# A change to a kernel

A Trainium2 kernel in raw Bass. Each change is traced through the code before it is run; then its result is given, and at the end why.

## The inputs

From the reference program:

~~~python
D_MODEL = 2048
BATCH = 1
SEQ = 256
DEPTH = 2
ATTN_WIDTH = D_MODEL // 2
ATTN_HEAD_DIM = 128
N_ATTN_HEADS = ATTN_WIDTH // ATTN_HEAD_DIM
MOBA_BLOCK = 256
MOBA_TOPK = 3
MOBA_Q_CHUNK = 16
ROPE_THETA = 10000.0
SSM_WIDTH = D_MODEL
SSM_HEAD_DIM = 64
N_SSM_HEADS = SSM_WIDTH // SSM_HEAD_DIM
SSM_GROUPS = 8
SSM_STATE = 128
SSM_CONV = 4
SSD_CHUNK = 256
DT_MIN = 1e-3
DT_MAX = 1e-1
MIX_WIDTH = ATTN_WIDTH + SSM_WIDTH
XBC_WIDTH = SSM_WIDTH + 2 * SSM_GROUPS * SSM_STATE
IN_SIZES = (ATTN_WIDTH, ATTN_WIDTH, ATTN_WIDTH, SSM_WIDTH, XBC_WIDTH, N_SSM_HEADS)
IN_WIDTH = sum(IN_SIZES)
IN_OFFSETS = tuple(int(o) for o in np.cumsum(IN_SIZES)[:-1])
D_FF = ((8 * D_MODEL // 3 + 255) // 256) * 256
FFN_CONV = 3
NORM_EPS = 1e-6
NEG_INF = -1e30
kernel_name = 'hymba_moba_ssd_convffn'
_drawn_inputs = setup_inputs
def setup_inputs(seed: int = 0) -> dict:
    key = jax.random.key(seed)
    ks = jax.random.split(key, 17)
    f32 = jnp.float32
    def nrm(k, shape, scale):
        return jax.random.normal(k, shape, f32) * scale
    def gain(k, shape):
        return 1.0 + 0.02 * jax.random.normal(k, shape, f32)
    dt0 = jnp.exp(jax.random.uniform(ks[6], (DEPTH, N_SSM_HEADS), f32, math.log(DT_MIN), math.log(DT_MAX)))
    return {
        'x': nrm(ks[0], (BATCH, SEQ, D_MODEL), 1.0),
        'ln1': gain(ks[1], (DEPTH, D_MODEL)),
        'w_in': nrm(ks[2], (DEPTH, D_MODEL, IN_WIDTH), D_MODEL ** -0.5),
        'attn_norm': gain(ks[3], (DEPTH, ATTN_WIDTH)),
        'ssm_conv_w': nrm(ks[4], (DEPTH, SSM_CONV, XBC_WIDTH), SSM_CONV ** -0.5),
        'ssm_conv_b': nrm(ks[5], (DEPTH, XBC_WIDTH), 0.02),
        'dt_bias': dt0 + jnp.log(-jnp.expm1(-dt0)),
        'a_log': jnp.log(jax.random.uniform(ks[7], (DEPTH, N_SSM_HEADS), f32, 1.0, 16.0)),
        'd_skip': gain(ks[8], (DEPTH, N_SSM_HEADS)),
        'ssm_norm': gain(ks[9], (DEPTH, SSM_WIDTH)),
        'w_out': nrm(ks[10], (DEPTH, MIX_WIDTH, D_MODEL), MIX_WIDTH ** -0.5),
        'ln2': gain(ks[11], (DEPTH, D_MODEL)),
        'w_up': nrm(ks[12], (DEPTH, D_MODEL, 2 * D_FF), D_MODEL ** -0.5),
        'ffn_conv_w': nrm(ks[13], (DEPTH, FFN_CONV, 2 * D_FF), FFN_CONV ** -0.5),
        'ffn_conv_b': nrm(ks[14], (DEPTH, 2 * D_FF), 0.02),
        'w_down': nrm(ks[15], (DEPTH, D_FF, D_MODEL), D_FF ** -0.5),
        'final_norm': gain(ks[16], (D_MODEL,)),
    }
def setup_inputs(seed=0):
    import zlib
    import numpy as np
    out = dict(_drawn_inputs(seed))
    spreads = {}
    factors = {'attn_norm': 4.356,
     'd_skip': 5.955,
     'ssm_norm': 3.217,
     'ln2': 3.516,
     'ffn_conv_b': 3.444,
     'final_norm': 2.903}
    for name, (base, spread) in spreads.items():
        noise = np.random.default_rng([zlib.crc32(name.encode()), seed]).standard_normal(out[name].shape)
        drawn = base * np.exp(spread * noise) if base else spread * noise
        out[name] = jnp.asarray(drawn.astype(out[name].dtype))
    for name, factor in factors.items():
        out[name] = (out[name] * factor).astype(out[name].dtype)
    return out
~~~

## The kernel

This version passes the check below. Parts that the changes do not touch are left out, as marked.

~~~python
from contextlib import ExitStack
import numpy as np
import concourse.bass as bass
from concourse import mybir
F32 = mybir.dt.float32
F32R = mybir.dt.float32r
ALU = mybir.AluOpType
ACT = mybir.ActivationFunctionType
AX_X = mybir.AxisListType.X
P = 128
LAYERS = 2
D = 2048
T = 256
TT = T // P
KD = D // P
HEADS = 8
GROUPS = 8
SSM_HEADS = 32
HD = 64
FF = 5632
KF = FF // P
# ... lines 22 to 27 left out
TRI = 3 * P
IN_TILES = 3 * HEADS + 6 * GROUPS
CH_IN, CH_OUT, CH_UP = IN_TILES * KD // CK, KD * KM // CK, 2 * KF * KD // CK
CT_DOWN = -(-KF // CK)
# ... lines 32 to 37 stand in the diff
R_DOWN = R_UP + CH_UP // RING
R_LAYER = R_DOWN + CH_DOWN // RING
T_A, T_S, T_OUT = 0, 3 * HEADS, IN_TILES
# ... lines 41 to 47 stand in the diff
TAPS = 12 * GROUPS + 4 * KF
TANHS = 6 * GROUPS + KF
C_SW = 0
# ... lines 51 to 55 left out
C_VB = C_VW + 3 * KF
C_LN1 = C_VB + KF
# ... lines 58 to 60 left out
C_DS = C_SN + 2 * GROUPS
C_LAYER = C_DS + 2 * GROUPS
# ... lines 63 to 69 stand in the diff
        def sem(name):
            return ctx.enter_context(nc.semaphore(name))
        X = sb("X", [KD, T])
        H = sb("H", [KD, 2, T], F32R)
# ... lines 74 to 76 left out
        CON = sb("CON", [CONST_COLS])
        PRM = sb("PRM", [PRM_COLS])
# ... lines 79 to 85 left out
        DG = sb("DG", [TT, P])
        VS = sb("VS", [TT])
        VAR = sb("VAR", [TT])
        RS = sb("RS", [TT])
        RSN = sb("RSN", [TT])
# ... lines 91 to 96 stand in the diff
        SINR = sb("SINR", [T], at=mix)
        O = sb("O", [HEADS, T], at=mix)
        BT = sb("BT", [T], at=mix)
        CT = sb("CT", [T], at=mix)
        XS = sb("XS", [2, T], at=mix)
        ACM = sb("ACM", [TT, SSM_HEADS], at=mix)
        ACF = sb("ACF", [T], at=mix)
        DT = sb("DT", [TT, SSM_HEADS], at=mix)
        AT = sb("AT", [TT, SSM_HEADS], at=mix)
        DW = sb("DW", [8, TT * SSM_HEADS], at=mix)
# ... lines 107 to 109 left out
        WDL = sb("WDL", [KD, SSM_HEADS], F32R, a1)
# ... lines 111 to 122 left out
        PR = sb("PR", [TRI], at=a3)
        PT = sb("PT", [TRI], at=a3)
        VTM = sb("VTM", [TT, P], at=a3)
# ... lines 126 to 135 stand in the diff
        NM = sb("NM", [TT], at=a2)
        RSUM = sb("RSUM", [TT], at=a2)
# ... lines 138 to 145 left out
        TP = bank("TP")
        PB = bank("PB")
        OB = bank("OB")
# ... lines 149 to 155 stand in the diff
        rates_ready = sem("decay_rates_ready")
        s_wdt = sem("dt_weights_loaded")
        landed = [sem(f"chunk_landed{j}") for j in range(RING)]
        hi_done = [sem(f"chunk_hi{j}") for j in range(RING)]
# ... lines 160 to 165 stand in the diff
        h_ready = sem("h_ready")
# ... lines 167 to 189 left out
        dt_v = sem("dt_vector_step")
        dt_a = sem("dt_scalar_step")
        acs_done = sem("decays_cumulated")
# ... lines 193 to 196 left out
        cb_done = sem("cb_done")
# ... lines 198 to 205 stand in the diff
        y_done = sem("ssd_out")
# ... lines 207 to 215 left out
        ident = CON[:, K_ID:K_ID + P]
        smask = CON[:, K_SM:K_SM + TRI]
        tri = CON[:, K_SM:K_SM + P]
        ones = CON[:, K_SM + P:K_SM + 2 * P]
        amask = CON[:, K_AM:K_AM + TRI]
        cos = CON[:, K_COS:K_COS + T]
        sin = CON[:, K_SIN:K_SIN + T]
        def col(L, first, i=0):
# ... lines 224 to 247 stand in the diff
                    for j in range(RING):
                        load(L * R_LAYER + R_OUT + i, j, w_out[L * CH_OUT + i * RING + j])
# ... lines 250 to 259 left out
            for q in range(4):
                sp.wait_ge(out_ready, 4 * q + 4)
                sp.dma_start(out[:, 4 * q:4 * q + 4], X[:, 4 * q:4 * q + 4]).then_inc(stored, 16)
            sp.wait_ge(stored, 64)
        @block.gpsimd
# ... lines 265 to 301 stand in the diff
        @block.tensor
        def _(pe):
# ... lines 304 to 312 stand in the diff
                for k in range(nk):
                    hi, lo = rhs(k)
# ... lines 315 to 317 left out
                    mm = pe.matmul(bank_[:, 0:T], wlo[j][:, w], hi, start=False, stop=(last and k == nk - 1))
                mm.then_inc(used[j], 1)
            def rhs_of(A, k0):
                return lambda k: (A[:, k0 + k, 0, :], A[:, k0 + k, 1, :])
            def tile(r0, n, t, b, side=None):
                pe.wait_ge(acc_read, t + 1)
                chunk(r0, n, rhs_of(H, 0), acc[b], True, False)
                if side is not None:
                    side()
                chunk(r0, n + 1, rhs_of(H, CK), acc[b], False, True)
# ... lines 328 to 334 left out
            def spread_rstd(c):
                pe.wait_ge(diag_ready, c + 1)
                pe.matmul(BC[:, 0:T], ones, DG[:].rearrange("p t m -> p (t m)"), start=True, stop=True)\
                    .then_inc(bc_ready, 1)
            def scores(u, c):
                pe.wait_ge(qk_ready, u * 2 + 2)
                pe.matmul(SC[:, 0:P], QR[:, c, 0:P], KR[:, c, 0:P], start=True, stop=True)
                pe.matmul(SC[:, P:TRI], QR[:, c, P:T], KR[:, c, :], start=True, stop=True)\
                    .then_inc(scores_ready, 1)
# ... lines 344 to 351 left out
            def weigh(u):
                pe.wait_ge(turned_copied, u * 2 + 2)
                pe.matmul(OB[:, 0:T], VTM[:, 0, :], PT[:, 0:T], start=True, stop=False)
                pe.matmul(OB[:, P:T], VTM[:, 1, :], PT[:, T:TRI], start=False, stop=True)\
                    .then_inc(o_done, 1)
            def sum_head(L, h, c):
                sum_squares(L * Q_LAYER + Q_ATT + h, c, SS_ATT + 2 * h)
# ... lines 359 to 365 stand in the diff
                        pe.matmul(o, lo, WDH[:, k, :], start=False, stop=False)
                        mm = pe.matmul(o, hi, WDL[:, k, :], start=False, stop=(k == KD - 1))
# ... lines 368 to 380 stand in the diff
                pe.matmul(SC[:, 0:T], BT[:, 0:P], CT[:, :], start=True, stop=True)
                pe.matmul(SC[:, T:TRI], BT[:, P:T], CT[:, P:T], start=True, stop=True).then_inc(cb_done, 1)
            def turn_x(Gi, j):
                pe.wait_ge(xbc_ready, Gi * 4 + 3 + j)
                if j:
                    pe.wait_ge(xd_ready, Gi * 2 + j)
# ... lines 387 to 471 stand in the diff
                banks = [SC, TP] if odd else acc
                for c in range(3):
                    for mm in range(2):
                        if c == 0:
                            pe.wait_ge(acc_read, t0 + mm + 1 - (2 if odd is not None and q is None else 0))
# ... lines 477 to 506 left out
                def side():
                    for p in range(2):
                        sum_squares(q0 + KD - 2 + p, p, 2 * (KD - 2 + p))
                    pe.wait_ge(h_ready, L * (2 * KD) + 2 * KD)
# ... lines 511 to 517 left out
            def w_down_stage(L):
# ... lines 519 to 526 left out
                with pe.Fori(0, KD // 2 - 1) as i:
                    tile_down(r0 + i * 3, 6, t0 + i * 2 + 1, 1)
                    sum_squares(q0 + i * 2, 0, i * 4)
                    tile_down(r0 + i * 3, 12, t0 + i * 2 + 2, 0)
# ... lines 531 to 561 stand in the diff
                act.wait_ge(used[j], r + 1)
                act.activation(whi[j][:, 0:size], raw[j][:, 0:size], ACT.Copy).then_inc(hi_done[j], 1)
            def residual(m, p, q, hn, gain, t=None):
# ... lines 565 to 572 left out
            def exps(u):
                act.wait_ge(nmax_ready, u + 1)
                act.activation(PR[:, 0:P], SCS[:, 0:P], ACT.Exp, bias=NM[:, 0:1], accum_out=RSUM[:, 0:1])
                act.activation(PR[:, P:TRI], SCS[:, P:TRI], ACT.Exp, bias=NM[:, 1:2],
                               accum_out=RSUM[:, 1:2]).then_inc(exp_done, 1)
            def copy_turned(u):
                act.wait_ge(turned, u + 1)
                act.activation(VTM[:].rearrange("p t m -> p (t m)"), TP[:, 0:T], ACT.Copy).then_inc(turned_copied, 1)
                act.activation(PT[:], PB[:, 0:TRI], ACT.Copy).then_inc(turned_copied, 1)
            def keep_head(L, h, u, c):
                act.wait_ge(o_done, u + 1)
                act.activation(O[:, bass.ds(h, 1), :] if not isinstance(h, int) else O[:, h, :], OB[:, 0:T], ACT.Copy)
                q = L * Q_LAYER + Q_ATT + h
                act.wait_ge(sq_used, q + 1)
                act.activation(SQ[:, c, :], OB[:, 0:T], ACT.Square).then_inc(sq_ready, 1)
# ... lines 588 to 591 left out
            def conv_start(L, cb, t, p, w, b):
                act.wait_ge(acc_read, t + 3)
                act.activation(CV[:, p, :], XP[:, p, 3:3 + T], ACT.Identity, scale=w, bias=b).then_inc(conv_base, 1)
            def tanh_of(p, taps=None, t=None):
                if taps is not None:
                    act.wait_ge(conv_tap, taps)
                if t is not None:
                    act.wait_ge(acc_read, t + 3)
                act.activation(TH[:, p, :], CV[:, p, :], ACT.Tanh).then_inc(tanh_done, 1)
# ... lines 601 to 608 stand in the diff
                act.wait_ge(sq_used, q + 1)
                act.activation(SQ[:, j, :], GY[:, j, :], ACT.Square).then_inc(sq_ready, 1)
            def split_wdt(L):
                act.wait_ge(s_wdt, L * 16 + 16)
                act.activation(WDH[:].rearrange("p k c -> p (k c)"), WDT[:].rearrange("p k c -> p (k c)"),
                               ACT.Copy).then_inc(wdt_hi, 1)
            def softplus_exp(L):
                act.wait_ge(dt_v, L * DT_V + DT_ABS)
                act.activation(DW[:, 2, :], DW[:, 1, :], ACT.Exp, scale=-1.0).then_inc(dt_a, 1)
                act.wait_ge(dt_a, L * 2 + 1)
                act.activation(DW[:, 3, :], DW[:, 2, :], ACT.Ln, bias=1.0).then_inc(dt_a, 1)
            def head_pair(L, i, first):
                r0, u = L * R_LAYER + R_A + i * 3, L * HEADS + i * 2
                for n in range(6):
# ... lines 623 to 636 stand in the diff
                lay = L * CONVS + g * 4
                taps = L * TAPS + g * 12
                def conv(i):
                    conv_start(L, lay + i, t0 + i, i % 2, col(L, C_SW + 3 * 4 * GROUPS, g * 4 + i),
                               col(L, C_SB, g * 4 + i))
                u7 = L * HEADS + HEADS - 1
# ... lines 643 to 649 left out
                if not first:
                    square_group(L, g - 1, Gi - 1, 0)
# ... lines 652 to 680 stand in the diff
                hi(r0, 12)
# ... lines 682 to 746 left out
            def w_down_stage(L):
# ... lines 748 to 760 left out
                with act.Fori(0, KD // 2 - 1) as i:
                    tile_down(r0 + i * 3, 6, i * 2)
# ... lines 763 to 778 stand in the diff
# ... lines 779 to 782 left out
        def _(dve):
            dve.sem_inc(acc_read, 2)
            for j in range(RING):
# ... lines 786 to 795 stand in the diff
                dve.tensor_tensor(wlo[j][:, 0:size], raw[j][:, 0:size], whi[j][:, 0:size].bitcast(F32),
                                  ALU.subtract).then_inc(lo_done[j], 1)
# ... lines 798 to 845 left out
            def normalise(u):
# ... lines 847 to 850 left out
                dve.tensor_scalar(PR[:, P:TRI], PR[:, P:TRI], RI[:, 1:2], None, ALU.mult).then_inc(probs_ready, 1)
# ... lines 852 to 854 left out
            def mix_lo(n, k, j):
                dve.wait_ge(mix_hi, n + 1)
                dve.tensor_tensor(part(M, k, 1), S2[:, j, :], part(M, k, 0).bitcast(F32),
# ... lines 858 to 880 stand in the diff
            def x_times_dt(Gi, g, j):
                dve.wait_ge(xt_done, Gi * 2 + j + 1)
                for hp in range(2):
                    d = DT[:, :, bass.ds(g * 4 + 2 * j + hp, 1)].broadcast_to([P, TT, HD])
                    ins = dve.tensor_tensor(
                        XD[:, j, :, hp * HD:hp * HD + HD],
                        TP[:, j * T:j * T + T].rearrange("p (t m) -> p t m", t=TT)[:, :, hp * HD:hp * HD + HD],
                        d, ALU.mult)
                ins.then_inc(xd_ready, 1)
            def add_skip(L, Gi, g, j):
                dve.wait_ge(y_done, Gi * 4 + 6)
                dve.scalar_tensor_tensor(Y[:, j, :], XS[:, j, :], col(L, C_DS, g * 2 + j),
                                         OB[:, j * T:j * T + T], ALU.mult, ALU.add).then_inc(y_ready, 1)
# ... lines 894 to 900 left out
            def wdt_low(L):
                dve.wait_ge(wdt_hi, L + 1)
                dve.tensor_tensor(WDL[:].rearrange("p k c -> p (k c)"), WDT[:].rearrange("p k c -> p (k c)"),
                                  WDH[:].rearrange("p k c -> p (k c)").bitcast(F32), ALU.subtract)\
                    .then_inc(wdt_ready, 1)
            def dt_steps(L):
                done = [0]
                def step(ins):
                    done[0] += 1
                    ins.then_inc(dt_v, 1)
                    dve.wait_ge(dt_v, L * DT_V + done[0])
                return step, done
            u_, ab, ex, ln, w1, rc, kh, lw = (DW[:, i, :] for i in range(8))
            def dt_first(L, step, done):
# ... lines 915 to 921 stand in the diff
            def dt_second(L, step, done):
# ... lines 923 to 932 left out
                for t in range(TT):
                    step(dve.tensor_tensor(AT[:, t, :], DT[:, t, :], ALG[:, bass.ds(L, 1), :], ALU.mult))
# ... lines 935 to 946 stand in the diff
                    c = 1 - n // 3
# ... lines 948 to 954 stand in the diff
# ... lines 955 to 970 left out
            def group(L, g, first):
                Gi = L * GROUPS + g
                r0, t0 = L * R_LAYER + R_S + g * 3, L * T_LAYER + T_S + g * 6
                taps, th = L * TAPS + g * 12, L * TANHS + g * 6
                u7 = L * HEADS + HEADS - 1
                def conv(i, dst, between=None):
# ... lines 977 to 979 left out
# ... lines 980 to 990 stand in the diff
                    dve.tensor_tensor(VT[:, 1, :], acc[1][:, 0:T], RB[:], ALU.mult).then_inc(acc_read, 1)
# ... lines 992 to 997 left out
                else:
# ... lines 999 to 1004 left out
# ... lines 1005 to 1048 stand in the diff
                g, Gi = GROUPS - 1, L * GROUPS + GROUPS - 1
# ... lines 1050 to 1119 left out
            def w_down_stage(L):
# ... lines 1121 to 1134 left out
                with dve.Fori(0, KD // 2 - 1) as i:
                    tile_down(r0 + i * 3, 6, i * 2, 0)
# ... lines 1137 to 1153 stand in the diff
                w_out_stage(L)
# ... lines 1155 to 1168 stand in the diff
           ln2, w_up, ffn_conv_w, ffn_conv_b, w_down, final_norm):
# ... lines 1170 to 1172 left out
    L = LAYERS
# ... lines 1174 to 1194 left out
    taps = [cols(a(ssm_conv_w)[:, k], s_order) for k in range(4)]
# ... lines 1196 to 1201 left out
    prm = np.concatenate([layer[i] for i in range(L)] + [a(final_norm).reshape(KD, P).T], axis=1)
# ... lines 1203 to 1209 left out
    consts = np.concatenate([np.eye(P, dtype=np.float32), le, one, le, block, zero, block,
                             np.concatenate([cs, cs]), np.concatenate([sn, -sn])], axis=1)
    nc = bacc.Bacc("TRN2", target_bir_lowering=False, num_devices=1)
    arrays = {
        "x": a(x)[0].T.reshape(KD, P, T).transpose(1, 0, 2), "consts": consts, "prm": prm,
        "dtb": a(dt_bias).reshape(-1), "alog": a(a_log).reshape(-1),
        "w_in": wi, "w_dt": wd, "w_out": wo, "w_up": wu, "w_down": wn,
# ... lines 1217 to 1222 stand in the diff
    got = r.results[0]["out"]
    return np.ascontiguousarray(got.transpose(1, 0, 2).reshape(D, T).T)[None]
~~~

## The check

Each version is built for the chip and then run in the instruction-level simulator with its race detector on. The run must end, and the outputs must be finite and agree with the reference within bounds. A version can fail by a data race, a semaphore race, a deadlock, NaN or inf, wrong values, a read of memory that it has not written, or a refusal by the build. The simulator fills memory that was never written with NaN and refuses most reads of bytes that still belong to an earlier tile.

## Change 1, to the kernel above

~~~diff
--- before.py
+++ after.py
@@ -32,6 +32,7 @@
 CH_DOWN = KD * CT_DOWN
 LAST_K = KF - CK * (CT_DOWN - 1)
 R_A = 0
+R_DT = 2
 R_S = 3 * HEADS * KD // CK // RING
 R_OUT = CH_IN // RING
 R_UP = R_OUT + CH_OUT // RING
@@ -41,7 +42,7 @@
 T_UP = T_OUT + KD
 T_DOWN = T_UP + 2 * KF
 T_LAYER = T_DOWN + KD
-Q_ATT, Q_SSM, Q_MID, Q_END = KD, KD + HEADS, KD + HEADS + 2 * GROUPS, 2 * KD + HEADS + 2 * GROUPS
+Q_ATT, Q_SSM, Q_MID, Q_END = 1, 1 + HEADS, 1 + HEADS + 2 * GROUPS, 1 + KD + HEADS + 2 * GROUPS
 Q_LAYER = 2 * KD + HEADS + 2 * GROUPS
 CHAINS = 3 + GROUPS
 CONVS = 4 * GROUPS + 2 * KF
@@ -63,7 +64,7 @@
 PRM_COLS = LAYERS * C_LAYER + KD
 K_ID, K_SM, K_AM, K_COS, K_SIN = 0, P, P + TRI, P + 2 * TRI, P + 2 * TRI + T
 CONST_COLS = K_SIN + T
-def hymba_trunk(nc, x, consts, prm, dtb, alog, w_in, w_dt, w_out, w_up, w_down, out):
+def hymba_trunk(nc, x, consts, prm, dtb, alog, w_in, w_dt, w_out, w_up, w_down, rows, out):
     with ExitStack() as ctx:
         def sb(name, shape, dt=F32, at=ctx):
             return at.enter_context(nc.sbuf_tensor(name, [P] + shape, dt))
@@ -91,6 +92,9 @@
         NEGHALF = sb("NEGHALF", [TT])
         DTB = sb("DTB", [LAYERS, SSM_HEADS])
         ALG = sb("ALG", [LAYERS, SSM_HEADS])
+        start = ExitStack()
+        XSQ = sb("XSQ", [KD, T], at=start)
+        start.close()
         mix = ExitStack()
         M = sb("M", [KM, 2, T], F32R, mix)
         COSR = sb("COSR", [T], at=mix)
@@ -126,10 +130,9 @@
         a3.close()
         a4 = ExitStack()
         CBM = sb("CBM", [TRI], at=a4)
-        SEG = sb("SEG", [2, TRI], at=a4)
+        ACB = sb("ACB", [4, T], at=a4)
         DE = sb("DE", [2, TRI], at=a4)
-        MT = sb("MT", [2, TRI], at=a4)
-        SEL = sb("SEL", [2, T], at=a4)
+        MT = sb("MT", [4, TRI], at=a4)
         XD = sb("XD", [2, TT, P], at=a4)
         a4.close()
         MX = sb("MX", [TT], at=a2)
@@ -149,7 +152,8 @@
         SS = bank("SS")
         BC = bank("BC")
         SS_ATT, SS_SSM = 2 * KD, 2 * KD + 2 * HEADS
-        s_x = sem("x_loaded")
+        s_x = [sem(f"x_loaded{i}") for i in range(4)]
+        s_prm = sem("parameters_loaded")
         s_const = sem("constants_loaded")
         pads_ready = sem("pads_ready")
         halved = sem("parameters_halved")
@@ -160,6 +164,8 @@
         lo_done = [sem(f"chunk_split{j}") for j in range(RING)]
         used = [sem(f"chunk_used{j}") for j in range(RING)]
         acc_read = sem("acc_read")
+        xsq_act = sem("x_squares_first_half")
+        xsq_pool = sem("x_squares_second_half")
         sq_ready = sem("square_ready")
         sq_used = sem("square_summed")
         h_hi = sem("h_hi")
@@ -198,8 +204,9 @@
         cbm_ready = sem("cb_masked")
         xt_done = sem("x_turned")
         xd_ready = sem("xdt_ready")
-        sel_ready = sem("decay_row_ready")
-        spread = sem("decay_row_spread")
+        acf_ready = sem("decay_rows_ready")
+        rows_kept = sem("decay_rows_kept")
+        rows_back = sem("decay_rows_in_all_partitions")
         seg_ready = sem("segment_ready")
         decay_ready = sem("decay_ready")
         mt_ready = sem("masked_decay_ready")
@@ -224,24 +231,26 @@
             return PRM[:, bass.ds(L * C_LAYER + first + i, 1)]
         def down_size(n):
             return LAST_K * P if n % CT_DOWN == CT_DOWN - 1 else CW
+        rows_of = rows.rearrange("(l g) (r t) -> l (g r) t", l=LAYERS, t=T)
         block = ctx.enter_context(nc.Block())
         @block.sync
         def _(sp):
-            sp.dma_start(X[:], x).then_inc(s_x, 16)
+            sp.dma_start(PRM[:], prm).then_inc(s_prm, 16)
+            for i in range(4):
+                sp.dma_start(X[:, 4 * i:4 * i + 4], x[:, 4 * i:4 * i + 4]).then_inc(s_x[i], 16)
             sp.dma_start(CON[:], consts).then_inc(s_const, 16)
-            sp.dma_start(PRM[:], prm).then_inc(s_const, 16)
             sp.dma_start(DTB[:].rearrange("p a b -> p (a b)"), dtb.partition_broadcast(P)).then_inc(s_const, 16)
             sp.dma_start(ALG[:].rearrange("p a b -> p (a b)"), alog.partition_broadcast(P)).then_inc(s_const, 16)
             def load(r, j, src, size=CW):
                 sp.wait_ge(lo_done[j], r + 1)
                 sp.dma_start(raw[j][:, 0:size], src).then_inc(landed[j], 16)
             with sp.Fori(0, LAYERS) as L:
-                with sp.Fori(0, R_S) as i:
+                with sp.Fori(0, R_DT) as i:
                     for j in range(RING):
                         load(L * R_LAYER + i, j, w_in[L * CH_IN + i * RING + j])
                 sp.wait_ge(h_ready, L * (2 * KD) + KD)
                 sp.dma_start(WDT[:].rearrange("p k c -> p (k c)"), w_dt[L]).then_inc(s_wdt, 16)
-                with sp.Fori(R_S, R_OUT) as i:
+                with sp.Fori(R_DT, R_OUT) as i:
                     for j in range(RING):
                         load(L * R_LAYER + i, j, w_in[L * CH_IN + i * RING + j])
                 with sp.Fori(0, CH_OUT // RING) as i:
@@ -265,37 +274,24 @@
         def _(pool):
             pool.memset(NEGHALF[:], -0.5).then_inc(pads_ready, 1)
             pool.memset(XP[:], 0.0).then_inc(pads_ready, 1)
-            pool.sem_inc(mt_ready, 2)
             pool.wait_ge(pads_ready, 2)
-            pool.wait_ge(s_const, 64)
             def rstd(c):
                 pool.wait_ge(var_ready, c + 1)
                 pool.tensor_tensor(RS[:], VAR[:], NEGHALF[:], ALU.pow).then_inc(rstd_ready, 1)
-            def select(L, Gi, g, r):
-                u = Gi * 4 + r
-                pool.wait_ge(spread, u + 1)
-                pool.tensor_tensor(SEL[0:32, r % 2, :], ACF[0:32, :],
-                                   CON[0:32, bass.ds(g * 4 + r, 1)].broadcast_to([32, T]), ALU.mult)\
-                    .then_inc(sel_ready, 1)
-            def decay_times_cb(Gi, r):
-                u = Gi * 4 + r
-                if r == 0:
-                    pool.wait_ge(cbm_ready, Gi + 1)
-                pool.wait_ge(decay_ready, u + 3)
-                pool.wait_ge(y_done, u + 1)
-                pool.tensor_tensor(MT[:, r % 2, :], CBM[:], DE[:, r % 2, :], ALU.mult).then_inc(mt_ready, 1)
+            for i in range(2, 4):
+                pool.wait_ge(s_x[i], 16)
+                pool.tensor_tensor(XSQ[:, 4 * i:4 * i + 4], X[:, 4 * i:4 * i + 4], X[:, 4 * i:4 * i + 4],
+                                   ALU.mult).then_inc(xsq_pool, 1)
             with pool.Fori(0, LAYERS) as L:
                 rstd(L * CHAINS)
+                pool.wait_ge(acf_ready, L + 1)
+                pool.dma_start(rows_of[L], ACF[0:32, :]).then_inc(rows_kept, 16)
                 rstd(L * CHAINS + 1)
                 with pool.Fori(0, GROUPS) as g:
-                    pool.wait_ge(dt_v, L * DT_V + DT_V)
-                    Gi = L * GROUPS + g
-                    for r in range(2):
-                        select(L, Gi, g, r)
-                    for r in range(4):
-                        decay_times_cb(Gi, r)
-                        if r < 2:
-                            select(L, Gi, g, r + 2)
+                    pool.wait_ge(rows_kept, L * 16 + 16)
+                    pool.wait_ge(seg_ready, L * (4 * GROUPS) + g * 4 + 2)
+                    pool.dma_start(ACB[:].rearrange("p r t -> p (r t)"),
+                                   rows[L * GROUPS + g].partition_broadcast(P)).then_inc(rows_back, 16)
                     rstd(L * CHAINS + 2 + g)
                 rstd(L * CHAINS + 2 + GROUPS)
             rstd(LAYERS * CHAINS)
@@ -304,9 +300,7 @@
             pe.sem_inc(sq_used, 2)
             for j in range(RING):
                 pe.sem_inc(used[j], 1)
-            pe.sem_inc(spread, 2)
             pe.sem_inc(y_done, 2)
-            pe.wait_ge(s_const, 64)
             def chunk(r0, n, rhs, bank_, first, last, nk=CK):
                 j, r = n % RING, r0 + n // RING
                 pe.wait_ge(lo_done[j], r + 2)
@@ -359,7 +353,7 @@
             def project_dt(L):
                 pe.wait_ge(wdt_ready, L + 1)
                 for t in range(TT):
-                    o = OB[:, t * SSM_HEADS:(t + 1) * SSM_HEADS]
+                    o = BC[:, T + t * SSM_HEADS:T + (t + 1) * SSM_HEADS]
                     for k in range(KD):
                         hi, lo = (H[:, k, i, t * P:t * P + P] for i in range(2))
                         pe.matmul(o, hi, WDH[:, k, :], start=(k == 0), stop=False)
@@ -368,13 +362,13 @@
                 mm.then_inc(dt_done, 1)
             def cumulate(L):
                 pe.wait_ge(dt_v, L * DT_V + DT_AT)
-                pe.matmul(PB[:, 0:32], tri, AT[:, 0, :], start=True, stop=True)
-                pe.matmul(PB[:, 32:64], ones, AT[:, 0, :], start=True, stop=False)
-                pe.matmul(PB[:, 32:64], tri, AT[:, 1, :], start=False, stop=True).then_inc(acs_done, 1)
+                pe.matmul(BC[:, 0:32], tri, AT[:, 0, :], start=True, stop=True)
+                pe.matmul(BC[:, 32:64], ones, AT[:, 0, :], start=True, stop=False)
+                pe.matmul(BC[:, 32:64], tri, AT[:, 1, :], start=False, stop=True).then_inc(acs_done, 1)
             def turn_decays(L):
-                pe.wait_ge(dt_v, L * DT_V + DT_ACM)
+                pe.wait_ge(dt_v, L * DT_V + DT_V)
                 for t in range(TT):
-                    mm = pe.transpose(PB[0:32, t * P:t * P + P], ACM[:, t, :], ident)
+                    mm = pe.transpose(BC[0:32, t * P:t * P + P], ACM[:, t, :], ident)
                 mm.then_inc(acs_done, 1)
             def c_times_b(Gi):
                 pe.wait_ge(xbc_ready, Gi * 4 + 2)
@@ -387,85 +381,65 @@
                 for t in range(TT):
                     mm = pe.transpose(TP[:, j * T + t * P:j * T + t * P + P], XS[:, j, t * P:t * P + P], ident)
                 mm.then_inc(xt_done, 1)
-            def spread_decays(Gi, r):
-                u = Gi * 4 + r
-                pe.wait_ge(sel_ready, u + 1)
-                if r % 2 == 0:
-                    pe.wait_ge(seg_ready, u + 2)
-                pe.matmul(PB[:, (r % 2) * T:(r % 2) * T + T], ones[0:32, :], SEL[0:32, r % 2, :],
-                          start=True, stop=True).then_inc(spread, 1)
             def ssd_head(Gi, r):
                 u, j, hp = Gi * 4 + r, r // 2, r % 2
                 if hp == 0:
                     pe.wait_ge(xd_ready, Gi * 2 + j + 1)
                     pe.wait_ge(y_ready, Gi * 2 + 2)
-                pe.wait_ge(mt_ready, u + 3)
+                pe.wait_ge(mt_ready, u + 1)
                 rows = slice(hp * HD, hp * HD + HD)
-                pe.matmul(OB[rows, j * T:j * T + T], XD[:, j, 0, rows], MT[:, r % 2, 0:T],
+                pe.matmul(OB[rows, j * T:j * T + T], XD[:, j, 0, rows], MT[:, r, 0:T],
                           start=True, stop=False, skip_group_check=True)
-                pe.matmul(OB[rows, j * T + P:j * T + T], XD[:, j, 1, rows], MT[:, r % 2, T:TRI],
+                pe.matmul(OB[rows, j * T + P:j * T + T], XD[:, j, 1, rows], MT[:, r, T:TRI],
                           start=False, stop=True, skip_group_check=True).then_inc(y_done, 1)
             def sum_group(L, g, j):
                 sum_squares(L * Q_LAYER + Q_SSM + 2 * g + j, j, SS_SSM + 2 * j)
             def head_pair(L, i, first):
                 r0, t0, u = L * R_LAYER + R_A + i * 3, L * T_LAYER + T_A + i * 6, L * HEADS + i * 2
-                def side(n):
+                def before_second():
+                    sum_squares(L * Q_LAYER, 1, 2 * (KD - 1))
+                    pe.wait_ge(h_ready, L * (2 * KD) + KD)
+                def middle(n):
                     c = 1 - n // 3
-                    v = u - 1 if c else u
-                    if c and first:
-                        if n == 2:
-                            scores(u, 0)
-                        return
-                    if n % 3 == 0:
-                        turn(v, c, t0 + (n - 1))
-                    elif n % 3 == 1:
-                        weigh(v)
-                    else:
-                        sum_head(L, i * 2 - 1 if c else i * 2, c)
-                        scores(v + 1, 1 - c)
+                    v = u - 1 if c else u - 0
+                    if (c and first) or n % 3 == 0:
+                        return None
+                    return (lambda: turn(v, c, t0 + (3 * (n // 3) - 1))) if n % 3 == 1 else (lambda: weigh(v))
+                def after(n):
+                    c = 1 - n // 3
+                    if n % 3 == 2:
+                        if not (c and first):
+                            sum_head(L, i * 2 - 1 if c else i * 2, c)
+                        scores(u + n // 3, 1 - c)
                 for n in range(6):
                     if n == 0 and first:
                         pe.wait_ge(h_ready, L * (2 * KD) + CK)
-                        tile(r0, 0, t0, 0, side=lambda: (
-                            sum_squares(L * Q_LAYER + KD - 1, 1, 2 * (KD - 1)),
-                            pe.wait_ge(h_ready, L * (2 * KD) + KD)))
+                        tile(r0, 0, t0, 0, side=before_second)
                         spread_rstd(L * CHAINS)
                     else:
-                        tile(r0, 2 * n, t0 + n, n % 2)
-                    side(n)
+                        tile(r0, 2 * n, t0 + n, n % 2, middle(n))
+                    after(n)
             def group(L, g, first):
                 Gi = L * GROUPS + g
                 r0, t0 = L * R_LAYER + R_S + g * 3, L * T_LAYER + T_S + g * 6
+                u7 = L * HEADS + HEADS - 1
                 tile(r0, 0, t0, 0)
-                if first:
-                    turn(L * HEADS + HEADS - 1, 1, t0 - 1)
-                else:
+                if not first:
                     sum_group(L, g - 1, 0)
                     sum_group(L, g - 1, 1)
-                tile(r0, 2, t0 + 1, 1)
-                if first:
-                    weigh(L * HEADS + HEADS - 1)
+                tile(r0, 2, t0 + 1, 1, (lambda: turn(u7, 1, t0 - 1)) if first else None)
+                if first:
                     cumulate(L)
-                else:
-                    spread_rstd(L * CHAINS + 1 + g)
-                tile(r0, 4, t0 + 2, 0)
+                tile(r0, 4, t0 + 2, 0, (lambda: (weigh(u7), turn_decays(L))) if first else
+                     (lambda: spread_rstd(L * CHAINS + 1 + g)))
                 if first:
                     sum_head(L, HEADS - 1, 1)
-                    turn_decays(L)
-                tile(r0, 6, t0 + 3, 1)
+                tile(r0, 6, t0 + 3, 1, lambda: c_times_b(Gi))
                 if first:
                     spread_rstd(L * CHAINS + 1)
-                c_times_b(Gi)
-                turn_x(Gi, 0)
-                spread_decays(Gi, 0)
-                spread_decays(Gi, 1)
-                tile(r0, 8, t0 + 4, 0)
+                tile(r0, 8, t0 + 4, 0, lambda: turn_x(Gi, 0))
                 turn_x(Gi, 1)
-                ssd_head(Gi, 0)
-                ssd_head(Gi, 1)
-                spread_decays(Gi, 2)
-                spread_decays(Gi, 3)
-                tile(r0, 10, t0 + 5, 1)
+                tile(r0, 10, t0 + 5, 1, lambda: (ssd_head(Gi, 0), ssd_head(Gi, 1)))
                 ssd_head(Gi, 2)
                 ssd_head(Gi, 3)
             def out_group(L, q, t0, r0, n0, odd, side=None):
@@ -531,31 +505,37 @@
                     sum_squares(q0 + i * 2 + 1, 1, i * 4 + 2)
                 tile_down(r0 + (KD // 2 - 1) * 3, 6, t0 + KD - 1, 1)
                 sum_squares(q0 + KD - 2, 0, 2 * (KD - 2))
+            pe.wait_ge(s_const, 48)
+            pe.wait_ge(xsq_act, 2)
+            pe.wait_ge(xsq_pool, 2)
             for m in range(KD - 1):
-                sum_squares(m, m % 2, 2 * m)
+                for t in range(TT):
+                    pe.matmul(SS[:, TT * m + t:TT * m + t + 1], XSQ[:, m, t * P:t * P + P], ones[:, 0:1],
+                              start=True, stop=True, skip_group_check=True)
             with pe.Fori(0, LAYERS) as L:
                 head_pair(L, 0, True)
+                project_dt(L)
                 with pe.Fori(1, HEADS // 2) as i:
                     head_pair(L, i, False)
-                project_dt(L)
                 group(L, 0, True)
                 with pe.Fori(1, GROUPS) as g:
                     group(L, g, False)
                 w_out_stage(L)
                 w_up_stage(L)
                 w_down_stage(L)
-            sum_squares(LAYERS * Q_LAYER + KD - 1, 1, 2 * (KD - 1))
+            sum_squares(LAYERS * Q_LAYER, 1, 2 * (KD - 1))
             spread_rstd(LAYERS * CHAINS)
         @block.scalar
         def _(act):
-            act.sem_inc(decay_ready, 2)
-            act.wait_ge(s_const, 64)
-            for L in range(LAYERS):
+            act.wait_ge(s_prm, 16)
+            def halve_and_rates():
+              for L in range(LAYERS):
                 half = PRM[:, L * C_LAYER:L * C_LAYER + C_HALF]
                 act.activation(half, half, ACT.Copy, scale=0.5).then_inc(halved, 1)
-            act.activation(ALG[:], ALG[:], ACT.Exp).then_inc(halved, 1)
-            act.wait_ge(halved, LAYERS + 1)
-            act.wait_ge(pads_ready, 2)
+              act.wait_ge(s_const, 48)
+              act.activation(ALG[:], ALG[:], ACT.Exp).then_inc(halved, 1)
+              act.wait_ge(halved, LAYERS + 1)
+              act.wait_ge(pads_ready, 2)
             def hi(r0, n, size=CW):
                 j, r = n % RING, r0 + n // RING
                 act.wait_ge(landed[j], r * 16 + 16)
@@ -601,8 +581,7 @@
             def decay(Gi, r):
                 u = Gi * 4 + r
                 act.wait_ge(seg_ready, u + 3)
-                act.wait_ge(mt_ready, u + 1)
-                act.activation(DE[:, r % 2, :], SEG[:, r % 2, :], ACT.Exp).then_inc(decay_ready, 1)
+                act.activation(DE[:, r % 2, :], DE[:, r % 2, :], ACT.Exp).then_inc(decay_ready, 1)
             def square_group(L, g, Gi, j):
                 act.wait_ge(gy_ready, Gi * 2 + j + 1)
                 q = L * Q_LAYER + Q_SSM + 2 * g + j
@@ -623,14 +602,13 @@
                     c = 1 - n // 3
                     v = u - 1 if c else u
                     hi(r0, 2 * n + 2)
-                    if not (c and first):
-                        if n % 3 == 0:
-                            exps(v)
-                        elif n % 3 == 1:
-                            copy_turned(v)
-                        else:
-                            keep_head(L, i * 2 - 1 if c else i * 2, v, c)
+                    if n % 3 == 0 and not (c and first):
+                        exps(v)
                     hi(r0, 2 * n + 3)
+                    if n % 3 == 1 and not (c and first):
+                        copy_turned(v)
+                    if n % 3 == 2 and not (c and first):
+                        keep_head(L, i * 2 - 1 if c else i * 2, v, c)
             def group(L, g, first):
                 Gi = L * GROUPS + g
                 r0, t0 = L * R_LAYER + R_S + g * 3, L * T_LAYER + T_S + g * 6
@@ -652,29 +630,29 @@
                     square_group(L, g - 1, Gi - 1, 1)
                 hi(r0, 4)
                 conv(0)
+                hi(r0, 5)
+                tanh_of(0, taps + 3)
                 if first:
                     copy_turned(u7)
-                tanh_of(0, taps + 3)
-                hi(r0, 5)
                 hi(r0, 6)
                 conv(1)
+                hi(r0, 7)
+                tanh_of(1, taps + 6)
                 if first:
                     keep_head(L, HEADS - 1, u7, 1)
-                tanh_of(1, taps + 6)
-                hi(r0, 7)
-                if not first:
+                else:
                     for j in range(2):
                         mix_tile(L * KM + HEADS + 2 * (g - 1) + j, HEADS + 2 * (g - 1) + j, S2[:, j, :])
                 hi(r0, 8)
                 conv(2)
+                hi(r0, 9)
                 tanh_of(0, taps + 9)
-                hi(r0, 9)
+                decay(Gi, 0)
+                decay(Gi, 1)
                 hi(r0, 10)
                 conv(3)
-                decay(Gi, 0)
+                hi(r0, 11)
                 tanh_of(1, taps + 12)
-                decay(Gi, 1)
-                hi(r0, 11)
                 if first:
                     for k in range(4):
                         mix_tile(L * KM + k, k, S2[:, k % 2, :])
@@ -763,16 +741,25 @@
                     tile_down(r0 + i * 3, 12, i * 2 + 1)
                 tile_down(r0 + (KD // 2 - 1) * 3, 6, KD - 2)
                 residual(KD - 1, 1, q0 + KD - 1, hn + KD - 1, next_gain(KD - 1), t0 + KD - 1)
-            act.wait_ge(s_x, 16)
-            for m in range(KD):
-                residual(m, m % 2, m, m, PRM[:, C_LN1 + m:C_LN1 + m + 1])
+            for i in range(4):
+                act.wait_ge(s_x[i], 16)
+                for m in range(4 * i, 4 * i + 4):
+                    gain = PRM[:, C_LN1 + m:C_LN1 + m + 1]
+                    if m < KD - 1:
+                        act.activation(H[:, m, 0, :], X[:, m, :], ACT.Identity, scale=gain).then_inc(h_hi, 1)
+                    else:
+                        residual(m, 1, 0, m, gain)
+                if i < 2:
+                    act.activation(XSQ[:, 4 * i:4 * i + 4], X[:, 4 * i:4 * i + 4], ACT.Square)\
+                        .then_inc(xsq_act, 1)
             hi(0, 0)
             hi(0, 1)
+            halve_and_rates()
             with act.Fori(0, LAYERS) as L:
                 head_pair(L, 0, True)
+                split_wdt(L)
                 with act.Fori(1, HEADS // 2) as i:
                     head_pair(L, i, False)
-                split_wdt(L)
                 group(L, 0, True)
                 with act.Fori(1, GROUPS) as g:
                     group(L, g, False)
@@ -786,10 +773,13 @@
                 dve.sem_inc(lo_done[j], 1)
             for s in (seg_ready, y_ready):
                 dve.sem_inc(s, 2)
-            dve.wait_ge(pads_ready, 2)
-            dve.wait_ge(halved, LAYERS + 1)
-            dve.tensor_scalar(ALG[:], ALG[:], -1.0, None, ALU.mult).then_inc(rates_ready, 1)
-            dve.wait_ge(rates_ready, 1)
+            dve.wait_ge(s_prm, 16)
+            def rates():
+                dve.wait_ge(s_const, 48)
+                dve.wait_ge(pads_ready, 2)
+                dve.wait_ge(halved, LAYERS + 1)
+                dve.tensor_scalar(ALG[:], ALG[:], -1.0, None, ALU.mult).then_inc(rates_ready, 1)
+                dve.wait_ge(rates_ready, 1)
             def lo(r0, n, size=CW):
                 j, r = n % RING, r0 + n // RING
                 dve.wait_ge(hi_done[j], r + 1)
@@ -858,23 +848,31 @@
                                   ALU.subtract).then_inc(mix_ready, 1)
             def scale_into_pad(b):
                 dve.tensor_tensor(XP[:, b, 3:3 + T], acc[b][:, 0:T], RB[:], ALU.mult).then_inc(acc_read, 1)
-            def tap(p, k, n, w, off):
+            def tap(p, k, n, w, off, meanwhile=None):
                 dve.scalar_tensor_tensor(CV[:, p, :], XP[:, p, off:off + T], w, CV[:, p, :], ALU.mult,
                                          ALU.add).then_inc(conv_tap, 1)
+                if meanwhile is not None:
+                    meanwhile()
                 dve.wait_ge(conv_tap, n + 1)
             def silu_into(dst, p, th, s):
                 dve.wait_ge(tanh_done, th + 1)
                 dve.scalar_tensor_tensor(dst, TH[:, p, :], 1.0, CV[:, p, :], ALU.add, ALU.mult).then_inc(s, 1)
             def segment(Gi, g, r):
+                if r == 0:
+                    dve.wait_ge(rows_back, Gi * 16 + 16)
+                if r >= 2:
+                    dve.wait_ge(mt_ready, Gi * 4 + r - 1)
+                for t in range(TT):
+                    ins = dve.tensor_scalar(DE[:, r % 2, t * T:T + t * P], ACB[:, r, t * P:T],
+                                            ACM[:, t, bass.ds(g * 4 + r, 1)], 0.0, ALU.subtract, ALU.min)
+                ins.then_inc(seg_ready, 1)
+            def masked_decay(Gi, r):
                 u = Gi * 4 + r
-                if r % 2 == 0:
-                    dve.wait_ge(spread, u + 4)
+                if r == 0:
+                    dve.wait_ge(cbm_ready, Gi + 1)
+                    dve.wait_ge(y_done, Gi * 4 + 2)
                 dve.wait_ge(decay_ready, u + 1)
-                b = (r % 2) * T
-                dve.tensor_scalar(SEG[:, r % 2, 0:T], PB[:, b:b + T], ACM[:, 0, bass.ds(g * 4 + r, 1)], 0.0,
-                                  ALU.subtract, ALU.min)
-                dve.tensor_scalar(SEG[:, r % 2, T:TRI], PB[:, b + P:b + T], ACM[:, 1, bass.ds(g * 4 + r, 1)], 0.0,
-                                  ALU.subtract, ALU.min).then_inc(seg_ready, 1)
+                dve.tensor_tensor(MT[:, r, :], DE[:, r % 2, :], CBM[:], ALU.mult).then_inc(mt_ready, 1)
             def mask_cb(Gi):
                 dve.wait_ge(cb_done, Gi + 1)
                 dve.tensor_tensor(CBM[:], SC[:, 0:TRI], smask, ALU.mult).then_inc(cbm_ready, 1)
@@ -915,7 +913,7 @@
                 dve.wait_ge(dt_done, L + 1)
                 for t in range(TT):
                     step(dve.scalar_tensor_tensor(
-                        DW[:, 0, t * 32:t * 32 + 32], OB[:, t * 32:t * 32 + 32], RSN[:, t:t + 1],
+                        DW[:, 0, t * 32:t * 32 + 32], BC[:, T + t * 32:T + t * 32 + 32], RSN[:, t:t + 1],
                         DTB[:, bass.ds(L, 1), :], ALU.mult, ALU.add))
                 step(dve.scalar_tensor_tensor(ab, u_, -1.0, u_, ALU.mult, ALU.max))
                 assert done[0] == DT_ABS
@@ -935,12 +933,11 @@
                 assert done[0] == DT_AT
             def dt_third(L, step, done):
                 dve.wait_ge(acs_done, L * 2 + 1)
-                step(dve.tensor_copy(ACM[:].rearrange("p t h -> p (t h)"), PB[:, 0:64]))
-                assert done[0] == DT_ACM
+                step(dve.tensor_copy(ACM[:].rearrange("p t h -> p (t h)"), BC[:, 0:64]))
+                assert done[0] == DT_V
             def dt_fourth(L, step, done):
                 dve.wait_ge(acs_done, L * 2 + 2)
-                step(dve.tensor_copy(ACF[0:32, :], PB[0:32, 0:T]))
-                assert done[0] == DT_V
+                dve.tensor_copy(ACF[0:32, :], BC[0:32, 0:T]).then_inc(acf_ready, 1)
             def head_pair(L, i, first):
                 r0, t0, u = L * R_LAYER + R_A + i * 3, L * T_LAYER + T_A + i * 6, L * HEADS + i * 2
                 for n in range(6):
@@ -948,7 +945,7 @@
                     v = u - 1 if c else u
                     if n == 0 and first:
                         lo(r0, 2)
-                        variance(L * CHAINS, L * Q_LAYER + KD, 0, KD, D)
+                        variance(L * CHAINS, L * Q_LAYER + 1, 0, KD, D)
                         diagonal(L * CHAINS)
                         lo(r0, 3)
                         keep_rstd(L * CHAINS, L * 2, True)
@@ -980,11 +977,9 @@
                     lo(r0, 2 * i + 4)
                     dve.wait_ge(conv_base, L * CONVS + g * 4 + i + 1)
                     for k in range(3):
-                        tap(p, k, taps + 3 * i + k, col(L, C_SW + (2 - k) * 4 * GROUPS, g * 4 + i), 2 - k)
-                    if between is not None:
-                        between()
+                        tap(p, k, taps + 3 * i + k, col(L, C_SW + (2 - k) * 4 * GROUPS, g * 4 + i), 2 - k,
+                            (lambda: lo(r0, 2 * i + 5)) if k == 0 else between if k == 1 else None)
                     silu_into(dst, p, th + i, xbc_ready)
-                    lo(r0, 2 * i + 5)
                 tile_ended(r0, -1)
                 if first:
                     step, done = dt_steps(L)
@@ -1005,44 +1000,49 @@
                     gate_y(Gi - 1, 1)
                     lo(r0, 3)
                 conv(0, BT[:])
-                if not first:
+                if first:
+                    dt_third(L, step, done)
+                else:
                     variance(L * CHAINS + 1 + g, L * Q_LAYER + Q_SSM + 2 * g, SS_SSM, 2, T)
                     diagonal(L * CHAINS + 1 + g)
-                conv(1, CT[:])
-                if first:
-                    dt_third(L, step, done)
-                else:
+                def norm_mix():
                     dve.wait_ge(bc_ready, L * CHAINS + 2 + g)
                     for j in range(2):
                         mix_norm(0, j, GY[:, j, :], col(L, C_SN, (g - 1) * 2 + j))
+                conv(1, CT[:], None if first else norm_mix)
+                if first:
+                    dt_fourth(L, step, done)
+                else:
                     for j in range(2):
                         mix_lo(L * KM + HEADS + 2 * (g - 1) + j, HEADS + 2 * (g - 1) + j, j)
-                conv(2, XS[:, 0, :])
-                if first:
-                    dt_fourth(L, step, done)
+                conv(2, XS[:, 0, :], lambda: (segment(Gi, g, 0), segment(Gi, g, 1)))
+                if first:
                     variance(L * CHAINS + 1, L * Q_LAYER + Q_SSM, SS_ATT, HEADS, HEADS * P)
                     diagonal(L * CHAINS + 1)
                 mask_cb(Gi)
+                conv(3, XS[:, 1, :], lambda: masked_decay(Gi, 0))
                 x_times_dt(Gi, g, 0)
-                conv(3, XS[:, 1, :], lambda: (segment(Gi, g, 0), segment(Gi, g, 1)))
                 if first:
                     dve.wait_ge(bc_ready, L * CHAINS + 2)
                     for k in range(4):
                         mix_norm(0, k % 2, O[:, k, :], col(L, C_AN, k))
                         mix_lo(L * KM + k, k, k % 2)
-                x_times_dt(Gi, g, 1)
+                masked_decay(Gi, 1)
+                segment(Gi, g, 2)
+                segment(Gi, g, 3)
                 tile_ended(r0, 9)
                 half_z(0)
                 lo(r0, 12)
-                segment(Gi, g, 2)
-                segment(Gi, g, 3)
+                x_times_dt(Gi, g, 1)
+                masked_decay(Gi, 2)
+                masked_decay(Gi, 3)
                 if first:
                     for k in range(4, 8):
                         mix_norm(0, k % 2, O[:, k, :], col(L, C_AN, k))
                         mix_lo(L * KM + k, k, k % 2)
                     dve.wait_ge(mix_ready, L * KM + HEADS)
+                lo(r0, 13)
                 silu_into(S2[:, 0, :], 0, th + 4, zs_ready)
-                lo(r0, 13)
             def w_out_stage(L):
                 r0, t0 = L * R_LAYER + R_OUT, L * T_LAYER + T_OUT
                 hn = L * (2 * KD) + KD
@@ -1137,17 +1137,16 @@
                     tile_down(r0 + i * 3, 12, i * 2 + 1, 1)
                 tile_down(r0 + (KD // 2 - 1) * 3, 6, KD - 2, 0)
                 take(r0 + (KD // 2 - 1) * 3, 11, KD - 1, 1)
-            dve.wait_ge(s_x, 16)
             for m in range(KD):
                 residual_lo(m, m, PRM[:, C_LN1 + m:C_LN1 + m + 1])
             lo(0, 0)
             lo(0, 1)
+            rates()
             with dve.Fori(0, LAYERS) as L:
                 head_pair(L, 0, True)
+                wdt_low(L)
                 with dve.Fori(1, HEADS // 2) as i:
                     head_pair(L, i, False)
-                    wdt_here = i
-                wdt_low(L)
                 group(L, 0, True)
                 with dve.Fori(1, GROUPS) as g:
                     group(L, g, False)
@@ -1155,14 +1154,14 @@
                 w_up_stage(L)
                 w_down_stage(L)
             c = LAYERS * CHAINS
-            variance(c, LAYERS * Q_LAYER + KD, 0, KD, D)
+            variance(c, LAYERS * Q_LAYER + 1, 0, KD, D)
             diagonal(c)
             dve.wait_ge(bc_ready, c + 1)
             for m in range(KD):
                 dve.scalar_tensor_tensor(X[:, m, :], X[:, m, :],
                                          PRM[:, LAYERS * C_LAYER + m:LAYERS * C_LAYER + m + 1], BC[:, 0:T],
                                          ALU.mult, ALU.mult).then_inc(out_ready, 1)
-DT_ABS, DT_AT, DT_ACM, DT_V = 3, 14, 15, 16
+DT_ABS, DT_AT, DT_V = 3, 14, 15
 C_NEXT = C_LAYER + C_LN1
 C_FAR = LAYERS * C_LAYER - C_NEXT
 def kernel(x, ln1, w_in, attn_norm, ssm_conv_w, ssm_conv_b, dt_bias, a_log, d_skip, ssm_norm, w_out,
@@ -1217,6 +1216,7 @@
     }
     arrays = {n: np.ascontiguousarray(v) for n, v in arrays.items()}
     args = [nc.dram_tensor(n, v.shape, F32, kind="ExternalInput").ap() for n, v in arrays.items()]
+    args.append(nc.dram_tensor("decay_rows", (L * GROUPS, 4 * T), F32, kind="Internal").ap())
     args.append(nc.dram_tensor("out", (P, KD, T), F32, kind="ExternalOutput").ap())
     hymba_trunk(nc, *args)
     r = run_bass_kernel_spmd(nc, [arrays], core_ids=[0])
~~~

### Trace

1. Diff inventory.
 - Constants: `R_DT = 2` is new. `Q_ATT, Q_SSM, Q_MID, Q_END` become 1, 9, 25, 41, and `DT_V` becomes 15.
 - SBUF: `XSQ` aliases the start of `mix`. In `a4`, `SEG` and `SEL` go, `ACB` [4,256] arrives and `MT` grows to four slots.
 - Semaphores: `s_x` is split in four. `s_prm`, `xsq_act`, `xsq_pool`, `acf_ready`, `rows_kept` and `rows_back` are new, while `sel_ready` and `spread` go.
 - SP: the DMAs are reordered and `WDT` loads earlier.
 - Pool: it squares half of X, writes `ACF` to DRAM `rows` and reads it back broadcast into `ACB`. The select and decay products leave it.
 - PE: `XSQ` sums, dt work moved from `OB`/`PB` to `BC`, attention steps placed between the two chunks of a tile, `spread_decays` removed.
 - ACT: startup split, Exp in place in `DE`, moved copies.
 - DVE: `rates()`, segments from `ACB`, `masked_decay`, a new group order.
 - Host: an Internal tensor (16, 1024).

2. Constants and square counts. Layer 0 starts with q=0 in SQ slot 1 (`residual(m, 1, 0, m, gain)`). Heads take q=1..8, with head 0 in slot 0. Groups take 9..24 from slot 0, mid 25..40, end 41..56. The last is q=56 = 1·`Q_LAYER` in slot 1, which is what `sum_squares(L * Q_LAYER, 1, 30)` consumes for L=1. Slots alternate throughout, and `variance(..., L * Q_LAYER + 1, ...)` counts one square at L=0. The numbering agrees.

3. Startup. Is `s_const` 48 complete? CON, DTB and ALG give 3·16; PRM has `s_prm`. `XSQ` slots 0..7 come from ACT (i=0,1) and 8..15 from Pool (i=2,3). PE waits for `xsq_act` 2 and `xsq_pool` 2, then reads m=0..14. DVE no longer waits on X itself, but `residual_lo` follows `h_hi`, which ACT increments after `s_x[i]`. `halve_and_rates` has its `s_const` wait outside the L loop and before the ALG Exp, and DVE's `rates()` needs `halved` 3. PE's wait on Pool has no return path, since Pool's squares wait only on `s_x[2]` and `s_x[3]`. Startup can advance.

4. `XSQ` is 16·256·4 = 16384 B, over the first part of `M` (24·2·256·4 = 49152 B). `M` is first written in group 0, long after PE's sums, whose results feed chain 0. No overlap in time.

5. Attention steps in `head_pair`. `turn` moves from after tile 0 to between chunks 2 and 3 of tile 1, and `weigh` to between chunks 4 and 5 of tile 2. Its t argument at n=1 is t0+(0−1)=t0−1, and at n=4 it is t0+2, as before. ACT's `copy_turned` now follows `hi(r0, 5)`, whose slot was last held by chunk 1, consumed in tile 0. PE reaches `turn` without chunk 5, so ACT and PE do not hold each other. The DVE lines of this stage are left out, but the later PE position only loosens what it must supply.

6. Segment and decay counts in a later group. `decay(Gi,0)` waits `seg_ready` u+3, with 2 preset: satisfied by segment 0. `segment` r=2 waits `mt_ready` Gi·4+1, so product 0 has read `DE` slot 0; r=3 waits Gi·4+2. `masked_decay` r=0 waits `y_done` Gi·4+2, which is all earlier heads given the preset 2, so the four `MT` slots are free. Pool refills `ACB` after `seg_ready` L·32+g·4+2, that is, after every earlier segment. These counts are sound.

7. DRAM round trip. `rows_of[L]` is [32,256] with row g·4+r; `rows[L * GROUPS + g]` is its 1024-element slice. The read is behind `rows_kept` L·16+16. The Trainium skill's page "DMA: Bandwidth & Descriptors" says a dependent DMA must be issued after the first one's full completion count; this wait supplies it. The data path is ordered.

8. Can the read-back be issued in time for group 0? Pool order for L=0:
 `rstd(L * CHAINS)`: `var_ready` ≥ 1.
 `pool.wait_ge(acf_ready, L + 1)`: 1, then the `rows_kept` DMA.
 `rstd(L * CHAINS + 1)`: `pool.wait_ge(var_ready, c + 1)` with c=1, so `var_ready` ≥ 2.
 Only then comes the g loop, where the DMA increments `rows_back`.

9. DVE order in group 0, first=True: `conv(0, BT[:])`, `dt_third`, `conv(1, CT[:], None)`, `dt_fourth` (increments `acf_ready` to 1), then `conv(2, XS[:, 0, :], lambda: (segment(Gi, g, 0), segment(Gi, g, 1)))`. In `conv`, the `between` callable goes to `tap` at k==1 and runs as `meanwhile()`. So `segment(0,0,0)` executes `dve.wait_ge(rows_back, Gi * 16 + 16)`, which is ≥ 16. Only after this conv comes `variance(L * CHAINS + 1, L * Q_LAYER + Q_SSM, SS_ATT, HEADS, HEADS * P)`, the supplier of the second `var_ready`.

10. Could another increment release either side? `rows_back` has a single incrementing line, the Pool DMA inside the g loop, and no preset. The body of `variance` is left out, but `rstd(c)` waits c+1 per chain. Before this point DVE has run only chain 0, so the count is 1. Chains 2 onward belong to groups g≥1 (`variance(L * CHAINS + 1 + g, ...)`) and later stages. Thus Pool waits for `var_ready` 2, DVE waits for `rows_back` 16, and each supply lies behind the other's wait in program order. No timing avoids it.

11. Does the cycle recur for g≥1? Pool's `rstd(L * CHAINS + 2 + g)` after DMA g is fed by the variance that group g+1 runs after conv(0), ahead of its conv(2) segments. Only group 0 closes a cycle.

12. Is group 0's conv(2) reached at all? `cumulate` needs `DT_AT`=14 and `turn_decays` needs `DT_V`=15, reached by `dt_third`. `turn_decays` lies between chunks 4 and 5, after `weigh(u7)`, and its acs count 2 feeds `dt_fourth`. ACT's `copy_turned(u7)` follows `hi(r0, 5)` and `tanh_of(0, taps + 3)`, whose taps come from conv(0). Nothing printed blocks earlier.

13. `a4` grows from 14848 to 16896 B; the full sum cannot be formed because allocations are left out. `ACB` overwrites `a3` bytes only after `acf_ready`, which follows `weigh(u7)`, so the last reads of `PT` and `VTM` precede it.

14. Weighing: buffers and counts hold where printed. The Pool/DVE cycle in group 0 of layer 0 is certain on every schedule and comes before any output. The forecast is a deadlock: Pool is expected to stop at `rstd(1)` and DVE at the `rows_back` wait.

Verdict before the run: it deadlocks (chance of passing: 3 in 100).

### Result

The version deadlocked.

~~~text
DeadlockException: Deadlock detected!
simulate(): machine quiescent with 15 timeline(s) still parked — deadlock:
  Core 0: DVE waits for PL, PL waits for DVE.
  The program has branches, so an instruction said to be still to come may never run.
  Core 0: DVE is stuck at I-5913 (TensorScalarPtr, kernel.py:866): decay_rows_in_all_partitions (Sem169) is 0 and must be >= 16. PL I-450 (DMACopy, kernel.py:293) would add 16, but comes 6 instructions after I-422, where PL is stuck.
  Core 0: PL is stuck at I-422 (TensorTensor, kernel.py:280): var_ready (Sem134) is 1 and must be >= 2. DVE I-5476 (TensorScalarPtr, kernel.py:805) adds 1 on each 
~~~

## Trying a fix

Step 10 found it: DVE I-5913 needs `rows_back` (Sem169) 16, while Pool I-422, `rstd(1)`, needs `var_ready` (Sem134) 2 before I-450. Change 1 put group 0's read-back behind that chain; it must be issued first. The message is cut.

~~~diff
--- before.py
+++ after.py
@@ -287,5 +287,4 @@
                 pool.wait_ge(acf_ready, L + 1)
                 pool.dma_start(rows_of[L], ACF[0:32, :]).then_inc(rows_kept, 16)
-                rstd(L * CHAINS + 1)
                 with pool.Fori(0, GROUPS) as g:
                     pool.wait_ge(rows_kept, L * 16 + 16)
@@ -293,5 +292,6 @@
                     pool.dma_start(ACB[:].rearrange("p r t -> p (r t)"),
                                    rows[L * GROUPS + g].partition_broadcast(P)).then_inc(rows_back, 16)
-                    rstd(L * CHAINS + 2 + g)
+                    rstd(L * CHAINS + 1 + g)
+                rstd(L * CHAINS + 1 + GROUPS)
                 rstd(L * CHAINS + 2 + GROUPS)
             rstd(LAYERS * CHAINS)
~~~

Group 0's DMA needs only `acf_ready`, `rows_kept` and the preset `seg_ready` 2. A later one needs the previous group's segments, which precede the current variance, so no cycle remains. The chains still run 0 to 10 in order, eleven per layer. The main risk is a fault that the deadlock hid, such as an overlap in left-out `a1` or `a3` allocations, or a missing wait later in the group. Chance of passing: 77 in 100.

The patched version passed the check.

The run confirms that Pool and DVE now get past group 0. The patched version was not run on a chip. The patch cures the fault. The read-back stays. In the loop `rstd(L * CHAINS + 1 + g)` now stands behind DMA g and ahead of DMA g + 1; group g runs the variance that feeds it, before the first segment of group g + 1.

The forecast's "needs only `acf_ready`, `rows_kept` and the preset `seg_ready` 2" is too narrow: `rstd(L * CHAINS)` still stands ahead, and at L=1 the `seg_ready` wait is for 34, which layer 0's segments supply.

## Why change 1 failed

Pool's waits are met in program order, so a wait cannot be released by work behind it. The rule comes from the code and the message.

Before the change the order was safe: DVE ran `variance(L * CHAINS + 1, ...)` after `conv(2, ...)`, and the first segments, which use what Pool's loop selects, only inside `conv(3, ...)`. A chip would be harmed: the Trainium skill's page on debugging hangs lists unsatisfiable semaphore waits as a cause of hangs (not run).

The trace in hindsight. The forecast was right. Steps 8 to 10 decided it. Step 10 rested on the left-out body of `variance`; the message's `var_ready` value settles that, and DVE's reaching the segment settles step 12's question.

Step 3 is false in "Pool's squares wait only on `s_x[2]` and `s_x[3]`": `pool.wait_ge(pads_ready, 2)` also precedes them, met by Pool's own two memsets, so its conclusion stands. Step 11 is false for the last trip in "fed by the variance that group g+1 runs": at g=7 the chain is 9 and no group 8 exists, so its supplier lies outside the printed groups. Step 5's remark on DVE rests on left-out lines; the patched version's pass shows no deadlock there.

To carry over. When a DMA issue is added to a queue that already carries a chain of waits, write out each wait ahead of the issue and check that its supplier does not itself sit behind the DMA's consumer, the first trip of the loop included.
